# Order in which the attention-branch rows are split into high and low parts during the conv-branch units on ScalarE and VectorE

A Trainium2 kernel in raw Bass, reviewed for correctness before it was run.

## The reference

~~~python
import jax, jax.numpy as jnp
from jax import lax
import numpy as np
D_MODEL = 2048
BATCH = 1
SEQ = 512
DEPTH = 1
DEC_BATCH = 8
DEC_SEQ = 1
PAST_LEN = 2048
PAGE_SIZE = 128
N_HEADS = 16
N_KV_HEADS = 2
HEAD_DIM = 64
GROUP = N_HEADS // N_KV_HEADS
ATTN_WIDTH = N_HEADS * HEAD_DIM
KV_WIDTH = N_KV_HEADS * HEAD_DIM
WINDOW = 128
BLOCK = WINDOW
ROPE_THETA = 10000.0
CONV_WIDTH = D_MODEL // 2
CONV_K = 3
D_FF = 5632
PLE_DIM = 256
RMS_EPS = 1e-6
IN_COLS = ATTN_WIDTH + 2 * KV_WIDTH + 3 * CONV_WIDTH + 2 * D_MODEL
kernel_name = "hybrid_swa_sink_shortconv_convffn_step"
def rmsnorm(x, g):
    xf = x.astype(jnp.float32)
    y = xf * lax.rsqrt(jnp.mean(xf * xf, axis=-1, keepdims=True) + RMS_EPS)
    return (y * g.astype(jnp.float32)).astype(x.dtype)
def rope(x, pos):
    half = HEAD_DIM // 2
    inv = ROPE_THETA ** (-jnp.arange(half, dtype=jnp.float32) / half)
    ang = pos.astype(jnp.float32)[:, None] * inv[None, :]
    cos = jnp.cos(ang)[None, :, None, :]
    sin = jnp.sin(ang)[None, :, None, :]
    xf = x.astype(jnp.float32)
    x1, x2 = xf[..., :half], xf[..., half:]
    return jnp.concatenate([x1 * cos - x2 * sin, x2 * cos + x1 * sin], axis=-1).astype(x.dtype)
def causal_dwconv(u, prev, w):
    full = jnp.concatenate([prev.astype(u.dtype), u], axis=1)
    T = u.shape[1]
    out = w[0] * full[:, 0:T]
    for k in range(1, CONV_K):
        out = out + w[k] * full[:, k:k + T]
    return out, full[:, -(CONV_K - 1):]
def sink_attention(q, k, v, mask, sinks):
    scale = HEAD_DIM ** -0.5
    s = jnp.einsum('nbqkgd,nbckd->nbkgqc', q, k).astype(jnp.float32) * scale
    s = jnp.where(mask[None, :, None, None], s, -jnp.inf)
    sink = sinks.astype(jnp.float32).reshape(N_KV_HEADS, GROUP)[None, None, :, :, None, None]
    sink = jnp.broadcast_to(sink, s.shape[:-1] + (1,))
    pr = jax.nn.softmax(jnp.concatenate([s, sink], axis=-1), axis=-1)[..., :-1]
    return jnp.einsum('nbkgqc,nbckd->nbqkgd', pr.astype(v.dtype), v)
def window_attention_prompt(q, k, v, sinks):
    N, T = q.shape[:2]
    nb = T // BLOCK
    qb = q.reshape(N, nb, BLOCK, N_KV_HEADS, GROUP, HEAD_DIM)
    kb = k.reshape(N, nb, BLOCK, N_KV_HEADS, HEAD_DIM)
    vb = v.reshape(N, nb, BLOCK, N_KV_HEADS, HEAD_DIM)
    def with_prev(xb):
        prev = jnp.pad(xb[:, :-1], ((0, 0), (1, 0), (0, 0), (0, 0), (0, 0)))
        return jnp.concatenate([prev, xb], axis=2)
    qi = jnp.arange(BLOCK)[:, None]
    ci = jnp.arange(2 * BLOCK)[None, :]
    rel = BLOCK + qi - ci
    band = (rel >= 0) & (rel < WINDOW)
    blk = jnp.arange(nb)[:, None, None]
    mask = band[None] & ((blk > 0) | (ci >= BLOCK)[None])
    o = sink_attention(qb, with_prev(kb), with_prev(vb), mask, sinks)
    return o.reshape(N, T, ATTN_WIDTH)
def window_attention_sample(q, k, v, buf_k, buf_v, sinks):
    N, T = q.shape[:2]
    kf = jnp.concatenate([buf_k.astype(k.dtype), k], axis=1)
    vf = jnp.concatenate([buf_v.astype(v.dtype), v], axis=1)
    qpos = PAST_LEN + jnp.arange(T)
    kpos = PAST_LEN - WINDOW + jnp.arange(WINDOW + T)
    rel = qpos[:, None] - kpos[None, :]
    mask = ((rel >= 0) & (rel < WINDOW))[None]
    o = sink_attention(q.reshape(N, 1, T, N_KV_HEADS, GROUP, HEAD_DIM), kf[:, None], vf[:, None], mask, sinks)
    return o.reshape(N, T, ATTN_WIDTH), kf[:, -WINDOW:], vf[:, -WINDOW:]
def layer(x, p, pos, prev_k, prev_v, prev_conv, prev_ffn, w, prompt):
    (g_mix_pre, g_mix_post, g_ffn_pre, g_ffn_post, w_in, sinks, conv_w, w_attn_branch,
     w_conv_branch, b_gate, w_o, w_ffn_up, ffn_conv_w, ffn_conv_b, w_ffn_down, w_ple, w_ple_gate) = w
    N, T = x.shape[:2]
    h = rmsnorm(x, g_mix_pre)
    proj = h @ w_in
    splits = [ATTN_WIDTH, ATTN_WIDTH + KV_WIDTH, ATTN_WIDTH + 2 * KV_WIDTH,
              ATTN_WIDTH + 2 * KV_WIDTH + CONV_WIDTH, ATTN_WIDTH + 2 * KV_WIDTH + 2 * CONV_WIDTH,
              ATTN_WIDTH + 2 * KV_WIDTH + 3 * CONV_WIDTH, ATTN_WIDTH + 2 * KV_WIDTH + 3 * CONV_WIDTH + D_MODEL]
    q, k, v, cb, cc, cu, ga, gb = jnp.split(proj, splits, axis=-1)
    q = rope(q.reshape(N, T, N_HEADS, HEAD_DIM), pos)
    k = rope(k.reshape(N, T, N_KV_HEADS, HEAD_DIM), pos)
    v = v.reshape(N, T, N_KV_HEADS, HEAD_DIM)
    if prompt:
        a = window_attention_prompt(q, k, v, sinks)
        new_k, new_v = k[:, -WINDOW:], v[:, -WINDOW:]
        prev_conv = jnp.zeros((N, CONV_K - 1, CONV_WIDTH), x.dtype)
        prev_ffn = jnp.zeros((N, CONV_K - 1, D_FF), x.dtype)
    else:
        a, new_k, new_v = window_attention_sample(q, k, v, prev_k, prev_v, sinks)
    conv_out, new_conv = causal_dwconv(cc * cu, prev_conv, conv_w)
    b_out = cb * conv_out
    branch_a = a @ w_attn_branch
    branch_b = b_out @ w_conv_branch
    merged = jax.nn.sigmoid(ga + b_gate[0]) * branch_a + jax.nn.sigmoid(gb + b_gate[1]) * branch_b
    x = x + rmsnorm(merged @ w_o, g_mix_post)
    h2 = rmsnorm(x, g_ffn_pre)
    up, gt = jnp.split(h2 @ w_ffn_up, 2, axis=-1)
    uc, new_ffn = causal_dwconv(up, prev_ffn, ffn_conv_w)
    f = (jax.nn.gelu(uc + ffn_conv_b, approximate=True) * gt) @ w_ffn_down
    x = x + rmsnorm(f, g_ffn_post)
    x = x + jax.nn.sigmoid(x @ w_ple_gate) * (p @ w_ple)
    return x, new_k, new_v, new_conv, new_ffn
def setup_inputs(seed: int = 0) -> dict:
    key = jax.random.key(seed)
    ks = jax.random.split(key, 26)
    f32 = jnp.float32
    def nrm(k, shape, scale=1.0):
        return jax.random.normal(k, shape, f32) * scale
    def gain(k):
        return 1.0 + 0.05 * jax.random.normal(k, (DEPTH, D_MODEL), f32)
    return {
        "x_prompt": nrm(ks[0], (BATCH, SEQ, D_MODEL)),
        "x_sample": nrm(ks[1], (DEC_BATCH, DEC_SEQ, D_MODEL)),
        "state_attn_k": nrm(ks[2], (DEPTH, DEC_BATCH, WINDOW, N_KV_HEADS, HEAD_DIM)),
        "state_attn_v": nrm(ks[3], (DEPTH, DEC_BATCH, WINDOW, N_KV_HEADS, HEAD_DIM)),
        "state_conv": nrm(ks[4], (DEPTH, DEC_BATCH, CONV_K - 1, CONV_WIDTH)),
        "state_ffn_conv": nrm(ks[5], (DEPTH, DEC_BATCH, CONV_K - 1, D_FF)),
        "p_prompt": nrm(ks[6], (DEPTH, BATCH, SEQ, PLE_DIM)),
        "p_sample": nrm(ks[7], (DEPTH, DEC_BATCH, DEC_SEQ, PLE_DIM)),
        "norm_mix_pre": gain(ks[8]),
        "norm_mix_post": gain(ks[9]),
        "norm_ffn_pre": gain(ks[10]),
        "norm_ffn_post": gain(ks[11]),
        "w_in": nrm(ks[12], (DEPTH, D_MODEL, IN_COLS), D_MODEL ** -0.5),
        "attn_sinks": nrm(ks[13], (DEPTH, N_HEADS), 0.5),
        "conv_w": nrm(ks[14], (DEPTH, CONV_K, CONV_WIDTH), CONV_K ** -0.5),
        "w_attn_branch": nrm(ks[15], (DEPTH, ATTN_WIDTH, D_MODEL), ATTN_WIDTH ** -0.5),
        "w_conv_branch": nrm(ks[16], (DEPTH, CONV_WIDTH, D_MODEL), CONV_WIDTH ** -0.5),
        "b_gate": nrm(ks[17], (DEPTH, 2, D_MODEL), 0.02),
        "w_o": nrm(ks[18], (DEPTH, D_MODEL, D_MODEL), D_MODEL ** -0.5),
        "w_ffn_up": nrm(ks[19], (DEPTH, D_MODEL, 2 * D_FF), D_MODEL ** -0.5),
        "ffn_conv_w": nrm(ks[20], (DEPTH, CONV_K, D_FF), CONV_K ** -0.5),
        "ffn_conv_b": nrm(ks[21], (DEPTH, D_FF), 0.02),
        "w_ffn_down": nrm(ks[22], (DEPTH, D_FF, D_MODEL), D_FF ** -0.5),
        "w_ple": nrm(ks[23], (DEPTH, PLE_DIM, D_MODEL), PLE_DIM ** -0.5),
        "w_ple_gate": nrm(ks[24], (DEPTH, D_MODEL, D_MODEL), D_MODEL ** -0.5),
    }
def reference(x_prompt, x_sample, state_attn_k, state_attn_v, state_conv, state_ffn_conv,
              p_prompt, p_sample, norm_mix_pre, norm_mix_post, norm_ffn_pre, norm_ffn_post,
              w_in, attn_sinks, conv_w, w_attn_branch, w_conv_branch, b_gate, w_o,
              w_ffn_up, ffn_conv_w, ffn_conv_b, w_ffn_down, w_ple, w_ple_gate):
    pos_prompt = jnp.arange(SEQ, dtype=jnp.int32)
    pos_sample = PAST_LEN + jnp.arange(DEC_SEQ, dtype=jnp.int32)
    xp, xs = x_prompt, x_sample
    kp_l, vp_l, cp_l, fp_l = [], [], [], []
    ks_l, vs_l, cs_l, fs_l = [], [], [], []
    for i in range(DEPTH):
        w = (norm_mix_pre[i], norm_mix_post[i], norm_ffn_pre[i], norm_ffn_post[i], w_in[i],
             attn_sinks[i], conv_w[i], w_attn_branch[i], w_conv_branch[i], b_gate[i], w_o[i],
             w_ffn_up[i], ffn_conv_w[i], ffn_conv_b[i], w_ffn_down[i], w_ple[i], w_ple_gate[i])
        xp, kp, vp, cp, fp = layer(xp, p_prompt[i], pos_prompt, None, None, None, None, w, True)
        xs, kss, vss, css, fss = layer(xs, p_sample[i], pos_sample, state_attn_k[i], state_attn_v[i],
                                       state_conv[i], state_ffn_conv[i], w, False)
        kp_l.append(kp); vp_l.append(vp); cp_l.append(cp); fp_l.append(fp)
        ks_l.append(kss); vs_l.append(vss); cs_l.append(css); fs_l.append(fss)
    new_k_p = jnp.stack(kp_l, 0)
    new_v_p = jnp.stack(vp_l, 0)
    new_c_p = jnp.stack(cp_l, 0)
    new_f_p = jnp.stack(fp_l, 0)
    new_k_s = jnp.stack(ks_l, 0)
    new_v_s = jnp.stack(vs_l, 0)
    new_c_s = jnp.stack(cs_l, 0)
    new_f_s = jnp.stack(fs_l, 0)
    return (xp, xs, new_k_p, new_v_p, new_c_p, new_f_p, new_k_s, new_v_s, new_c_s, new_f_s)
_drawn_inputs = setup_inputs
def setup_inputs(seed=0):
    import zlib
    import numpy as np
    out = dict(_drawn_inputs(seed))
    spreads = {}
    factors = {'attn_sinks': 8.0, 'b_gate': 8.0, 'ffn_conv_b': 5.062}
    for name, (base, spread) in spreads.items():
        noise = np.random.default_rng([zlib.crc32(name.encode()), seed]).standard_normal(out[name].shape)
        drawn = base * np.exp(spread * noise) if base else spread * noise
        out[name] = __import__('jax').numpy.asarray(drawn.astype(out[name].dtype))
    for name, factor in factors.items():
        out[name] = (out[name] * factor).astype(out[name].dtype)
    return out
~~~

## The kernel before

This version deadlocked:

~~~text
DeadlockException: Deadlock detected!
simulate(): machine quiescent with 8 timeline(s) still parked — deadlock:
  core 0 I-16210: parked on SemWait { wait: SyncWait { sync_type: semaphore, id: 192, ant_name: Some("s4_done"), wait_mode: sem_ge_imm, wait_value: Some(70), wait_reg: None }, receive_overhead_ns: 8 }
  core 0 I-16212: parked on DeviceAcquire { device: Engine { engine: Activation, component: WAIT_STAGE }, role: OTHER, parts: DeviceParts { mask: 65535, mode: 0 } }
  core 0 I-16214: parked on DeviceAcquire { device: Engine { engine: Activation, component: WAIT_STAGE }, role: OTHER, parts: DeviceParts { mask: 65535, mode: 0 } }
  core 0 I-23859: parked on SemWait { wait: SyncWait { sync_type: semaphore, id: 172, ant_name: Some("br_hi_rdy"), wait_mode: sem_ge_imm, wait_value: Some(14), wait_reg: None }, receive_overhead_ns: 7 }
  core 0 I-23861: parked on DeviceAcquire { device: Engine { engine: DVE, component: WAIT_STAGE }, role: OTHER, parts: DeviceParts { mask: 65535, mode: 0 } }
  core 0 I-30583: parked on SemWait { wait: SyncWait { sync_type: semaphore, id: 195, ant_name: Some("v_used"), wait_mode: sem_ge_imm, wait_value: Some(540), wait_reg: None }, receive_overhead_ns: 8 }
  core 0 I-622: parked on SemWait { wait: SyncWait { sync_type: semaphore, id: 194, ant_name: Some("v_lo_rdy"), wait_mode: sem_ge_imm, wait_value: Some(482), wait_reg: None }, receive_overhead_ns: 0 }
[cut]
~~~

Parts that the change does not touch are left out, as marked.

~~~python
from contextlib import ExitStack
import concourse.bass as bass
from concourse import mybir
import numpy as np
P = 128
D = 2048
KD = D // P
TP, TS = 512, 8
T = TP + TS
HALF = T // 2
HD, NH, NKV, GRP = 64, 16, 2, 8
KA = NH * HD // P
FF = 5632
KF = FF // P
PLE = 256
KP = PLE // P
BLK = 128
NB = TP // BLK
EPS = 1e-6
SCALE = HD ** -0.5
KH = 8
U_Q, U_CONV, U_SIG = 2, 6, 18
U_BR = 32
U_O = U_BR + KD // 2
U_UP = U_O + KD // 2
U_DOWN = U_UP + KF
DOWN_NK = (8, 8, 6)
U_GATE = U_DOWN + 8 * 3
U_END = U_GATE + KD // 2
SETS = ((0, U_BR, 8), (U_O, 8, 8), (U_UP, KF, 8),
        (U_DOWN, 8, 8), (U_DOWN + 8, 8, 8), (U_DOWN + 16, 8, 6), (U_GATE, 8, 8))
NBR = 2 * KD
PLAIN = (0, U_UP, U_GATE)
BR_H = 14 * U_BR + 7 * (U_O - U_BR)
PLE_H = BR_H + 2 * KD + 14 * (U_UP - U_O)
NPH = 8
R_CONV = U_BR + 1
R_BR = R_CONV + KD // 4
R_PLE = R_BR + KD // 4 + KD // 2
NR = R_PLE + 1 + U_END - U_UP
# ... lines 41 to 44 left out
ATT = {U_CONV + 7: 0, U_CONV + 10: 1, **{U_SIG + n: n + 2 for n in range(14)}}
LAST = max(ATT)
def first_key(n):
    return BLK if n < 4 else 0
TURN = {u + 1: n for u, n in ATT.items() if u != LAST}
STORING = [u for u in range(U_BR) if kind(u) in "qgB"]
# ... lines 51 to 70 left out
C_MIXPRE, C_MIXPOST, C_FFNPRE, C_FFNPOST = 0, KD, 2 * KD, 3 * KD
C_CONVW = 4 * KD
C_BGATE = C_CONVW + 3 * KA
C_FCONVW = C_BGATE + 2 * KD
C_FCONVB = C_FCONVW + 3 * KF
NCHAN = C_FCONVB + KF
def build(nc, sstream, x_in, p_in, chan_in, sinkp_in, sinks_in, cstate_in, fstate_in,
# ... lines 78 to 80 left out
    ALU, ACT, AX = mybir.AluOpType, mybir.ActivationFunctionType, mybir.AxisListType
    with ExitStack() as ctx:
# ... lines 83 to 90 left out
        XB = T * 4
        HB = KH * HALF * 4
# ... lines 93 to 114 left out
        SLOTS = ("11", "12", "21", "A", "E", "4", "6")
# ... lines 116 to 121 left out
        KC = KA // 2
# ... lines 123 to 159 left out
        SR = 3 * 32 + GRP
# ... lines 161 to 209 left out
        cs_s = sub("cs_s", [P, KA, TS])
        o[0] = max(o[0], r_c + XB)
        chan = sub("chan", [P, NCHAN])
        ones = sub("ones", [P, P])
# ... lines 214 to 222 left out
        def scratch(name, shape):
            return nc.dram_tensor(name, shape, f32, kind="Internal").ap()
# ... lines 225 to 232 left out
        pair = [ctx.enter_context(nc.psum_tensor(f"pair{i}", [P, 2, 512], f32)) for i in range(4)]
        bank = [pair[2][:, 0, :], pair[2][:, 1, :], pair[3][:, 0, :], pair[3][:, 1, :]]
        def keys_of(g, j):
            return bank[g].rearrange("p (v j s) -> p v j s", v=2, j=2)[:, :, j, :]
        def previous(g):
            return keys_of(g, 0)
        def current(g):
            return keys_of(g, 1)
        def both(i):
            return pair[i][:, :, 0:HALF]
        def two(ap):
            return ap.rearrange("p (h t) -> p h t", h=2)
        def set_of(u):
            return max(s for s, (u0, _, _) in enumerate(SETS) if u >= u0)
        def is_first(u):
            return u == SETS[set_of(u)][0]
        def is_last(u):
            return u == U_END - 1 or is_first(u + 1)
        def nk_of(u):
            return SETS[set_of(u)][2]
        def square_of(u, m):
            return (0, 4 * (u - U_O) + m) if u < U_UP else (1, 4 * (u - U_DOWN - 16) + m)
        def added_squares(phase, n):
            return 32 * phase + 1 + n
        def is_second(u):
            return u > 0 and is_first(u - 1)
        def earlier(u, s=None):
            return sum(p <= (u if s is None else SETS[s][0]) for p in PLAIN)
        S_GATE = len(SETS) - 1
        def early_split(s):
            return s in (1, 3, 4, 5)
        def in_fp32(u, j):
            return is_first(u) or is_second(u) and (j >= 5 or not early_split(set_of(u)))
        def low_order(s):
            return (0, 3, 1, 5, 2, 4, 6) if s == S_GATE else (0, 1, 2, 3, 4, 5, 6)
        def by_dma(u):
            return 2 <= u < U_CONV + 2 or U_BR <= u < U_O or u > U_O and u not in PLAIN
        def sums_of(u, h):
            if u < U_BR:
                return 2 * (u - earlier(u)) + h + 1
            if u < U_O:
                return sums_of(U_BR - 1, 1) + u - U_BR + 1
            return sums_of(U_O - 1, 0) + 2 * (u - U_O - earlier(u) + earlier(U_O)) + h + 1
        def summed(u):
            return sum(by_dma(w) for w in range(u + 1))
        def sum_ready_1(eng, u, h):
            if by_dma(u):
                eng.wait_ge(s1_dma, 32 * summed(u))
            else:
                eng.wait_ge(s1_done, 2 * sum(not by_dma(w) for w in range(1, u)) + h + 1)
        def split_of(units):
            return [(u, j, h) for u in units for j in range(7) if not in_fp32(u, j) for h in range(2)]
        SPLIT = [("first", i, 0) for i in range(8)] + split_of(range(U_BR))
        SPLIT += [(u, j, u % 2) for u in range(U_BR, U_O) for j in range(7)]
        BR_S = len(SPLIT)
        SPLIT += [("br", m, h) for m in range(KD) for h in range(2)]
        SPLIT += split_of(range(U_O, U_UP))
        PLE_S = len(SPLIT)
        SPLIT += [("ple", i, 0) for i in range(NPH)]
        SPLIT += split_of(range(U_UP, U_END))
        place = {x: n for n, x in enumerate(SPLIT)}
        def s_of(u, j, h=0):
            return place[u, j, h]
        def rows_used(k):
            return k - 1
        def used_by(n):
            u, j, h = SPLIT[n]
            if u == "first":
                return rows_used(4 * (j // 2) + 3) - 1
            if u == "br":
                return BR_H + 2 * j + h
            return PLE_H + j if u == "ple" else h_of(u, j, h)
        def split_src(n):
            u, j, h = SPLIT[n]
            if u == "first":
                r, q = r_of(0), 2 * (j % 2) + j // 4
                return r, q, s_raw[r % 2][q][:, (j // 2 % 2) * 4 * P:(j // 2 % 2 + 1) * 4 * P]
            if u == "br":
                r, q = R_BR + j // 4, j % 4
                return r, q, s_raw[r % 2][q][:, h * 4 * P:(h + 1) * 4 * P]
            if u == "ple":
                r, q = R_PLE, j // 2
                return r, q, s_raw[r % 2][q][:, (j % 2) * 4 * P:(j % 2 + 1) * 4 * P]
            return r_of(u), {0: 0, 3: 1, 6: 3}.get(j), w_src(u, j, h)
        def w_src(u, j, h):
            raw = s_raw[r_of(u) % 2]
            src = (raw[0], s_one, raw[0], raw[1], raw[2], raw[1], raw[3])[j]
            n = nk_of(u) // 2 * P
            return src[:, h * n:(h + 1) * n]
        def x_tile(k):
            return raw4[:, 0:2, k, :] if k < KH else raw4[:, 2:4, k - KH, :]
        HOLDS = [("11", "12", t2, "21", "4", b22, "6")
                 for t2, b22 in (("E", "A"), ("E", "A"), ("E", "A"), ("E", "A"), ("E", "A"),
                                 ("E", "A"), ("A", "E"))]
        FORM_AT = {0: 0, 3: 1, 5: 2, 4: 3, 1: 4, 2: 5, 6: 6}
        CONV_FORM_AT = {0: 0, 1: 1, 3: 2, 5: 3, 2: 4, 4: 5, 6: 6}
        def halved(u):
            return u == "br" or isinstance(u, int) and U_BR <= u < U_O
        def of_form(s):
            return s if s < 3 else s - 3
        def f_tile(t):
            c = min(t // 16, 2)
            upper, k = divmod(t - 16 * c, DOWN_NK[c])
            return bool(upper), k, 8 * c + k
        def uppers(t):
            return sum(f_tile(w)[0] for w in range(t))
        def lowers(t):
            return t - uppers(t)
        def halves(s, h):
            kh = SETS[s][2] // 2
            return slice(h * kh, (h + 1) * kh)
        def raw_of(s, j):
            if s == S_GATE and j in (0, 3, 5):
                k0, half = {0: (0, 0), 3: (KH, 0), 5: (KH, 1)}[j]
                return y_sb[:, k0:k0 + KH, half * HALF:(half + 1) * HALF]
            return slot_raw[HOLDS[s][j]]
        def b12_of(s):
            return y_sb[:, 0:KH, HALF:T] if s == S_GATE else slot_raw["12"]
        def lo_of(s, j):
            return slot_lo[HOLDS[s][j]]
        def slot_free(eng, s, j):
            if s == 1:
                eng.wait_ge(v_used, BR_H + (2 * KD if j == 6 else 0))
            elif s:
                before = HOLDS[s - 1].index(HOLDS[s][j])
                eng.wait_ge(v_used, h_of(SETS[s][0] - 1, before, 1) + 1)
        def sem(name):
            return ctx.enter_context(nc.semaphore(name))
        chan_ready = sem("chan_ready")
        tab_ready = sem("tab_ready")
        p_ready = sem("p_ready")
        X_PARTS = ((0, 1), (1, 2), (2, 4), (4, 6), (6, 8), (8, 10), (10, 12), (12, 14), (14, 16))
        x_part = [sem(f"x_part{i}") for i in range(len(X_PARTS))]
        kv_first = sem("kv_first")
        bias_half = sem("bias_half")
        sq_ready = sem("sq_ready")
        sq_added = sem("sq_added")
        x_rdy = sem("x_rdy")
        x_hi_rdy = sem("x_hi_rdy")
        x_lo_rdy = sem("x_lo_rdy")
        g_first = sem("g_first")
        kv_used = sem("kv_used")
        kv_out = sem("kv_out")
        h_rdy = sem("h_rdy")
        sum_ready = sem("sum_ready")
        xsq_summed = sem("xsq_summed")
        half_sum_rdy = sem("half_sum_rdy")
        root_rdy = sem("root_rdy")
        dve_step = sem("dve_step")
        pool_set = sem("pool_set")
        rope_in = [sem(f"rope_in{i}") for i in range(2)]
        rope_sin = sem("rope_sin")
        rope_cos = sem("rope_cos")
        rope_done = sem("rope_done")
        qs_rdy = sem("qs_rdy")
        h_stored = [sem(f"h_stored{i}") for i in range(2)]
        v_turned = sem("v_turned")
        v_stored = sem("v_stored")
        state_done = sem("state_done")
        k_placed = sem("k_placed")
        kc_in = sem("kc_in")
        sample_pe = sem("sample_pe")
        sample_act = sem("sample_act")
        sample_dve = sem("sample_dve")
        as_rdy = sem("as_rdy")
        as_stored = sem("as_stored")
        z_rdy = sem("z_rdy")
        cv_tap = sem("cv_tap")
        cv_rdy = sem("cv_rdy")
        b_rdy = sem("b_rdy")
        cf_rdy = sem("cf_rdy")
        cf_stored = sem("cf_stored")
        gate_rdy = sem("gate_rdy")
        mask_ready = sem("mask_ready")
        wrapped = sem("wrapped")
        q_in = [sem(f"q_in{i}") for i in range(2)]
        sc_ready = sem("sc_ready")
        m_ready = sem("m_ready")
        e_ready = sem("e_ready")
        prob_ready = sem("prob_ready")
        pT_ready = sem("pT_ready")
        pT_out = sem("pT_out")
        pv_ready = sem("pv_ready")
        a_rdy = sem("a_rdy")
        a_stored = [sem(f"a_stored{i}") for i in range(2)]
        br_in = [sem(f"br_in{i}") for i in range(4)]
        br_hi_rdy = sem("br_hi_rdy")
        br_rdy = sem("br_rdy")
        g_rd = [sem(f"g_rd{i}") for i in range(2)]
        br_free = sem("br_free")
        merged_ready = sem("merged_ready")
        sq_h_rdy = sem("sq_h_rdy")
# ... lines 425 to 478 left out
        def _(sp):
# ... lines 480 to 595 left out
            PIECES = (("11", 0, 0), ("12", 0, 1), ("21", 1, 0), ("22", 1, 1))
# ... lines 597 to 1093 left out
        def _(act):
# ... lines 1095 to 1129 left out
            for i, (a, b) in enumerate(X_PARTS):
                act.wait_ge(x_part[i], 16 if i < 2 or b % KH == 0 else 48)
                for k in range(a, b):
                    nc.scalar.activation(x_tile(k), two(x_raw[:, k, :]), ACT.Copy,
                                         scale=chan[:, C_MIXPRE + k:C_MIXPRE + k + 1]).then_inc(x_rdy, 1)
                    if k >= 2:
                        act.wait_ge(sq_added, max(k - 2, 1))
                    nc.scalar.activation(sq_a[k % 2][:, :], x_raw[:, k, :], ACT.Square)\
                      .then_inc(sq_ready, 1)
# ... lines 1139 to 1274 left out
            def y_square(u, m):
                phase, n = square_of(u, m)
                if phase or n >= 2:
                    act.wait_ge(sq_h_added, added_squares(phase, max(n - 1, 0)))
                i = (u - U_O) if u < U_UP else (u - U_DOWN - 16)
                act.wait_ge((c11_out, c22_out, c12_out, c21_out)[m], u + 1)
# ... lines 1281 to 1336 left out
                act.wait_ge(pv_ready, n + 1)
                if n >= 2:
                    act.wait_ge(a_stored[n % 2], 16 * (n // 2))
                nc.scalar.activation(a_st[n % 2][:, :, :],
                                     bank[2][:, 0:256].rearrange("p (v s) -> p v s", v=2),
                                     ACT.Copy).then_inc(a_rdy, 1)
            def conv_first(m):
                for n in range(2):
                    act.wait_ge(z_rdy, 2 * m + n + 1)
                    if m:
                        act.wait_ge(cf_stored, 16 * m)
                    c = C_CONVW + 2 * KA + 2 * m + n
                    nc.scalar.activation(cv[n][:, 0:TP], d_h[(U_CONV + 3 * m + 1) % 2][:, n, 0:TP],
                                         ACT.Copy, scale=chan[:, c:c + 1]).then_inc(cv_tap, 1)
            def sample_scaled():
                act.wait_ge(sample_pe, 2)
                act.wait_ge(pool_set, 5)
                for r in (64, 96):
                    nc.scalar.activation(ss_sb[r:r + GRP, :, :],
                                         bank[2][r:r + GRP, :].rearrange("p (n s) -> p n s", n=TS // 2),
                                         ACT.Copy, scale=SCALE).then_inc(sample_act, 1)
            def sample_exp():
                act.wait_ge(sample_dve, 2)
                nc.scalar.activation(ss_sb[:, :, :], ss_sb[:, :, :], ACT.Exp).then_inc(sample_act, 1)
                nc.scalar.activation(small[0:SR, 2, 0:4], small[0:SR, 1, 0:4], ACT.Exp)\
                  .then_inc(sample_act, 1)
            def h_evac(u, i):
                d, k = d_h[u % 2], kind(u)
                late = 7 if u == 1 else 0
                if i == 0 and 1 < u < U_CONV + 3:
                    fourth(u - 1, d_h[(u - 1) % 2][:, 1, 0:HALF])
                if u and kind(u - 1) == "g" and i - late in (0, 1):
                    sigmoid_g(u - 1, i - late)
                if i == (0 if is_first(u) else 1):
                    if stores_before(u):
                        act.wait_ge(h_stored[u % 2], 16 * stores_before(u))
                    if k == "B":
                        act.wait_ge(z_rdy, 2 * ((u - U_CONV) // 3) + 2)
                    if U_CONV + 3 <= u <= U_SIG + 1 and kind(u - 2) == "u":
                        act.wait_ge(cv_rdy, 2 * ((u - 2 - U_CONV) // 3) + 1)
                    copied(u, 0, d[:, 0, 0:HALF], r1_out)
                if i == 3:
                    if U_CONV + 3 <= u <= U_SIG + 1 and kind(u - 2) == "u":
                        act.wait_ge(cv_rdy, 2 * ((u - 2 - U_CONV) // 3) + 2)
                    copied(u, 1, d[:, 1, HALF:T], r5_out)
                if i == 5:
                    copied(u, 2, d[:, 0, HALF:T], r2_out)
                if k == "B" and i == 2:
                    conv_first((u - U_CONV) // 3)
                if u == U_CONV + 3 and i == 4:
                    sample_scaled()
                if u == U_CONV + 3 and i == 7:
                    sample_exp()
                if u in TURN and i == 9:
                    attention_out(TURN[u])
                if u in ATT and i == 3:
                    exponentials(ATT[u])
                if u == LAST and i in (6, 8, 10, 11):
                    cf_high({6: 0, 8: 1, 10: 2, 11: 3}[i])
                if u == LAST and i == 12:
                    attention_out(ATT[u])
                if u == LAST and i == 13:
                    cf_high(4)
                    cf_high(5)
            def cf_high(j):
                act.wait_ge(op_in[j], 16)
                nc.scalar.activation(cf_hi[j][:, :, :], cf_raw[j][:, :, :], ACT.Copy).then_inc(br_hi_rdy, 1)
            d = d_h[0]
            plain_unit(0, d[:, 0, 0:HALF], d[:, 0, HALF:T], d[:, 1, HALF:T], d[:, 1, 0:HALF])
            by(0, h_evac)
            def br_high(k):
                act.wait_ge(br_in[k // 2], 16)
                act.wait_ge(v_used, h_of(U_BR - 1, 6, 1) + 1)
                nc.scalar.activation(br_hi(k), br_raw[:, k, :], ACT.Copy)\
                  .then_inc(br_hi_rdy, 1)
            def conv_unit(u):
                n = s_of(u, 0, u % 2)
                m = 2 * (u - U_BR)
                for j in range(7):
                    if j == 0:
                        copied(u, 0, x_tile(m)[:, 0, :], r1_out)
                    if j == 1:
                        copied(u, 1, x_tile(m + 1)[:, 1, :], r5_out)
                    if j == 2:
                        copied(u, 2, x_tile(m)[:, 1, :], r2_out)
                    if j == 6:
                        fourth(u, x_tile(m + 1)[:, 0, :])
                    v_high(n + j + 4)
                    if u == U_BR and j == 0:
                        cf_high(6)
                    if u == U_BR and j in (3, 4):
                        sigmoid_g(U_BR - 1, j - 3)
                    if u == U_BR and j == 5:
                        warm(ACT.Sqrt, 2)
                    if u > U_BR + 1 and (j == 4 or j == 5 and u > U_O - 3):
                        br_high(u - U_BR - 2 if j == 4 else u - U_BR)
            for u in range(U_BR, U_O):
                conv_unit(u)
            for m in range(KD - 2):
                v_high(BR_S + 2 * m + 4)
                v_high(BR_S + 2 * m + 5)
            by(1, wo_evac)
            half_root(0, 1)
            y_square(U_UP - 1, 3)
            half_root(0, 0)
            def ple_evac(t):
                if t % 2 == 0:
                    act.wait_ge(ple_done, t // 2 + 1)
                else:
                    act.wait_ge(v_used, PLE_H + t // 2 + 1)
                if t < 4:
                    act.wait_ge(v_used, h_of(U_UP - 1, 6, 1) + 1)
                nc.scalar.activation(two(ple_sb[:, t, :]), both((3, 1, 0)[t % 3]), ACT.Copy)\
                  .then_inc(ple_free, 1)
            def square_x(n):
                act.wait_ge(xn_rdy, n + 1)
                if n == 0:
                    act.wait_ge(v_used, h_of(U_UP - 1, 6, 1) + 1)
                if 7 <= n < 13:
                    act.wait_ge(xsq_summed, n - 6)
                if n >= 13:
                    act.wait_ge(sq_added, KD - 1 + max(n - 13, 1))
                nc.scalar.activation(sq_x[n % 7][:, :], y_sb[:, n, :], ACT.Square)\
                  .then_inc(sq_ready, 1)
            def raw_row(n):
                act.wait_ge(xn_rdy, n + 1)
                nc.scalar.activation(x_tile(n), two(y_sb[:, n, :]), ACT.Copy,
                                     scale=chan[:, C_FFNPRE + n:C_FFNPRE + n + 1]).then_inc(u_rdy, 1)
            def ple_out(t):
                ple_evac(t)
                if t in (1, 3, 5, 7):
                    v_high(PLE_S + 4 + t // 2)
            tiles_before = {0: (0, 1, 2, 3), 1: (4,), 2: (5,), 3: (6,), 4: (7, 8), 5: (9,), 7: (10,),
                            8: (11,), 9: (12,), 10: (13,), 11: (14,)}
            for n in range(11):
                for t in tiles_before.get(n, ()):
                    ple_out(t)
                raw_row(n)
                square_x(n)
            ple_out(14)
            raw_row(11)
            ple_out(15)
            square_x(11)
            raw_row(12)
            raw_row(13)
            for n in range(12, KD):
                square_x(n)
            root(1)
            warm(ACT.Gelu_apprx_tanh, 3)
            def gelu(t):
                act.wait_ge(fconv_ready, t + 1)
                if t:
                    act.wait_ge(f_ready, t)
                nc.scalar.activation(ge[:, :], fcv[:, :], ACT.Gelu_apprx_tanh,
                                     bias=chan[:, C_FCONVB + t:C_FCONVB + t + 1])\
                  .then_inc(gelu_ready, 1)
            def tap(t):
                u = U_UP + t
                act.wait_ge(c11_out, u + 1)
                act.wait_ge(c12_out, u + 1)
                if t == 0:
                    act.wait_ge(u_late, 3)
                nc.scalar.activation(fcv[:, 0:TP], fzb[t % 2][:, 0:TP], ACT.Copy,
                                     scale=chan[:, C_FCONVW + t:C_FCONVW + t + 1]).then_inc(conv_tap, 1)
            def up_evac(u, i):
                t = u - U_UP
                z = fzb[u % 2]
                late = 6 if t == 1 else 0
                if i == late and t:
                    tap(t - 1)
                if i == (0 if is_first(u) else 1):
                    if t >= 2:
                        act.wait_ge(fconv_ready, t - 1)
                    copied(u, 0, z[:, 2:2 + HALF], r1_out)
                if i == 3:
                    if t >= 2:
                        act.wait_ge(f_ready, t - 1)
                    copied(u, 1, g_half[u % 2][:, :], r5_out)
                if i == 4 + late and t:
                    gelu(t - 1)
                if i == 5:
                    copied(u, 2, z[:, 2 + HALF:2 + T], r2_out)
            act.wait_ge(x_stored[2], 16)
            act.wait_ge(x_stored[3], 16)
            plain_unit(2, fzb[0][:, 2:2 + HALF], fzb[0][:, 2 + HALF:2 + T], g_half[0][:, :], None)
            by(2, up_evac)
            def first_down(u, i):
                if u == U_DOWN and i == 0:
                    tap(KF - 1)
                if u == U_DOWN and i == 5:
                    gelu(KF - 1)
# ... lines 1528 to 1580 left out
        def _(dve):
# ... lines 1582 to 1678 left out
            def sample_max():
# ... lines 1680 to 1686 left out
                dve.wait_ge(sample_act, 2)
                st.done(dve.tensor_reduce(sm[:, 0, :], ss_sb[:, :, :], AX.X, ALU.max))
                st.wait()
                st.done(dve.tensor_scalar(sm[:, 0, :], sm[:, 0, :], sinks[0:SR, :], None, ALU.max))
                st.wait()
                dve.tensor_scalar(sm[:, 1, :], sm[:, 0, :], -1.0, sinks[0:SR, :], ALU.mult, ALU.add)\
# ... lines 1693 to 1722 left out
            def shifts(n):
                w = n % 4
                sk = sinkp[:, 4 * w:4 * w + 4]
                for g in range(NKV):
                    dve.wait_ge(wrapped, 2 * n + g + 1)
                    st.done(dve.tensor_reduce(small[:, 0, 2 * g:2 * g + 2], current(g), AX.X, ALU.max))
                st.wait()
                st.done(dve.scalar_tensor_tensor(out=small[:, 0, 0:4], in0=small[:, 0, 0:4], scalar=SCALE,
                                                 in1=sk, op0=ALU.mult, op1=ALU.max))
                st.wait()
                st.done(dve.tensor_scalar(small[:, 1, 0:4], small[:, 0, 0:4], -1.0, None, ALU.mult))
# ... lines 1734 to 1804 left out
            def cf_low(j):
                dve.wait_ge(br_hi_rdy, j + 1)
                dve.tensor_tensor(cf_lo[j][:, :, :], cf_raw[j][:, :, :],
                                  cf_hi[j][:, :, :].bitcast(f32), ALU.subtract).then_inc(br_rdy, 1)
            def br_low(k):
                dve.wait_ge(br_hi_rdy, 7 + k + 1)
                dve.tensor_tensor(br_lo[:, k, :], br_raw[:, k, :],
# ... lines 1812 to 1853 left out
            def rows_done(u, k):
                dve.wait_ge(v_used, h_of(u, 0) + max(k - 1, 1))
            def first_free(s, j):
                if s == 0:
# ... lines 1858 to 2156 left out
                        turn_q(KA)
                    if i == 8:
                        place_k()
                if k == "B":
                    m = (u - U_CONV) // 3
                    if i in (0, 1):
                        conv_z(m, i)
                    if i == 3:
                        conv_tap1(m, 0)
                    if i == 6:
                        conv_tap0(m, 0)
                if u and kind(u - 1) == "B":
                    m = (u - 1 - U_CONV) // 3
                    if i == 0:
                        conv_tap1(m, 1)
                    if i == 1:
                        conv_tap0(m, 1)
                    if i in (2, 3):
                        conv_b(m, i - 2)
                    if 4 <= i <= 7:
                        conv_form(m, (1, 2, 4, 6)[i - 4])
                if u == U_CONV + 3:
                    if i == 3:
                        sample_max()
                    if i == 10:
                        sample_prob()
                if u == U_CONV + 4:
                    if i == 3:
                        sample_turned()
                    if i == 8:
                        sample_out()
                if u in TURN and i == 3:
                    turned(TURN[u])
                if u == LAST and i == 10:
                    turned(ATT[u])
                if u in ATT:
                    if i in (0, 1):
                        wrap(ATT[u], i)
                    if i == 2:
                        shifts(ATT[u])
                    if i == 6:
                        probabilities(ATT[u])
                sums(u, i, d[:, 0, 0:HALF], d[:, 0, HALF:T], d[:, 1, HALF:T])
                if u == LAST and i in (7, 9, 11, 12):
                    cf_low({7: 0, 9: 1, 11: 2, 12: 3}[i])
                if i == 13 and not 0 < u < U_CONV + 2:
                    produced(u, 6)
                    dve.tensor_copy(d[:, 1, 0:HALF], x_bank(u)).then_inc(c21_out, 1)
                if u == LAST and i == 13:
                    cf_low(4)
            v_low(2)
            v_low(3)
            st.wait()
            for k in range(KH):
                h_row(k)
            for k in range(KH, KH + 4):
                x_low(k)
            v_low(4)
            v_low(5)
            dve.wait_ge(h_rdy, KH)
            both_halves(t1, 0)
            for k in range(KH + 4, KD):
                x_low(k)
            v_low(6)
            v_low(7)
            for k in range(KH, KD):
                h_row(k)
            dve.wait_ge(h_rdy, KD)
            by(0, h_evac)
            def conv_gated(m):
                u = U_BR + m // 2
                for e in ((c11_out, c12_out), (c22_out, c21_out))[m % 2]:
                    dve.wait_ge(e, u + 1)
                dve.wait_ge(g_rd[m % 2], 16 * (m // 2 + 1))
                dve.scalar_tensor_tensor(out=x_tile(m), in0=two(g_in[m % 2][:, :]), scalar=1.0, in1=x_tile(m),
                                         op0=ALU.add, op1=ALU.mult).then_inc(br_free, 1)
            def conv_unit(u):
                n, h = s_of(u, 0, u % 2), u % 2
                m = 2 * (u - U_BR)
                for j in range(7):
                    if j in (3, 4, 5):
                        sums(u, 2 * j + 1, x_tile(m)[:, 0, :], x_tile(m)[:, 1, :], x_tile(m + 1)[:, 1, :])
                    if j == 0:
                        s4(u, h)
                    if j == 4 and u + 1 < U_O:
                        s2(u + 1, 1 - h)
                    v_low(n + j + 4)
                    if u == U_BR and j in (0, 1):
                        cf_low(5 + j)
                    if u > U_BR and j in (1, 2):
                        conv_gated(m - 3 + j)
                    if j == 3 and u + 1 < U_O:
                        loaded(u + 1, 2)
                        s3(u + 1, 1 - h)
                    if u > U_BR + 1 and (j == 5 or j == 6 and u > U_O - 3):
                        br_low(u - U_BR - 2 if j == 5 else u - U_BR)
            def branch(m):
                dve.wait_ge(v_used, BR_H + 2 * m + 2)
                dve.wait_ge(g_rd[m % 2], 16 * (KD // 2 + m // 2 + 1))
                row, g = x_tile(m), two(g_in[m % 2][:, :])
                if m:
                    dve.wait_ge(merged_ready, m)
                dve.scalar_tensor_tensor(out=two(ma_sb[:, :]), in0=g, scalar=1.0, in1=both(2 + m % 2),
                                         op0=ALU.add, op1=ALU.mult).then_inc(br_free, 1)
                dve.wait_ge(br_free, KD + m + 1)
                dve.tensor_tensor(row, row, two(ma_sb[:, :]), ALU.add).then_inc(merged_ready, 1)
            for u in range(U_BR, U_O):
                conv_unit(u)
            conv_gated(KD - 2)
            conv_gated(KD - 1)
            for m in range(KD):
                branch(m)
                if m + 2 < KD:
                    v_low(BR_S + 2 * m + 4)
                    v_low(BR_S + 2 * m + 5)
                if m == KH + 1:
                    dve.wait_ge(merged_ready, KH)
                    both_halves(t1, 1)
                if m == KH + 4:
                    dve.wait_ge(merged_ready, KH + 4)
                    t2(1, 0)
                    t3(1, 0)
                if m == KD - 2:
                    both_halves(s1, U_O)
                    both_halves(s3, U_O)
            dve.wait_ge(merged_ready, KD)
            def wo_evac(u, i):
                y_evac(False, True)(u, i)
                if u == U_UP - 1 and i == 9:
                    p_low()
            by(1, wo_evac)
            def new_x(gain, turn, after={}):
                def product(k):
                    dve.scalar_tensor_tensor(out=y_sb[:, k, :], in0=y_sb[:, k, :],
                                             scalar=chan[:, gain + k:gain + k + 1], in1=rstd[:, :],
                                             op0=ALU.mult, op1=ALU.mult).then_inc(xu_rdy, 1)
                def add(k):
                    if k % KH == 0:
                        for t in (2 * (k // KH), 2 * (k // KH) + 1):
                            dve.wait_ge(op_in[t], 64 * turn + 32)
                    dve.wait_ge(xu_rdy, KD * turn + k + 1)
                    dve.tensor_tensor(two(y_sb[:, k, :]), two(y_sb[:, k, :]), x_tile(k), ALU.add)\
                       .then_inc(xn_rdy, 1)
                product(0)
                add(0)
                product(1)
                for k in range(2, KD):
                    product(k)
                    add(k - 1)
                    if k in after:
                        after[k]()
                add(KD - 1)
            half_invert(2, 1)
            half_invert(3, 0)
            st.wait()
            new_x(C_MIXPOST, 0, {2: lambda: v_low(PLE_S + 4), 4: lambda: v_low(PLE_S + 5),
                                 6: lambda: v_low(PLE_S + 6), 8: lambda: v_low(PLE_S + 7)})
            def late_row(n):
                dve.wait_ge(xn_rdy, n + 1)
                dve.tensor_scalar(x_tile(n), two(y_sb[:, n, :]), chan[:, C_FFNPRE + n:C_FFNPRE + n + 1],
                                  None, ALU.mult).then_inc(u_late, 1)
            def square_add(n):
                dve.wait_ge(sq_ready, KD + n + 1)
                if n > 7:
                    dve.wait_ge(sq_added, KD - 1 + n - 7)
                dve.tensor_tensor(sq_sum[:, :], sq_x[6][:, :] if n == 7 else sq_sum[:, :], sq_x[n % 7][:, :],
                                  ALU.add).then_inc(sq_added, 1)
            late_row(KD - 2)
            late_row(KD - 1)
            for n in range(7, KD):
                square_add(n)
            invert(4)
            st.wait()
            def conv(t, step):
                z = fzb[t % 2]
                def w(n):
                    c = C_FCONVW + n * KF + t
                    return chan[:, c:c + 1]
                if step == 0:
                    if t == 0:
                        dve.wait_ge(u_late, 3)
                    dve.wait_ge(c11_out, U_UP + t + 1)
                    dve.wait_ge(c12_out, U_UP + t + 1)
                    if t:
                        dve.wait_ge(gelu_ready, t)
                    dve.scalar_tensor_tensor(out=fcv[:, TP:T], in0=z[:, TP + 2:T + 2], scalar=w(2),
                                             in1=fs_s[:, t, :], op0=ALU.mult, op1=ALU.add)\
                       .then_inc(conv_step, 1)
                    dve.tensor_copy(ftail[:, t, :], z[:, TP:T + 2])
                if step == 1:
                    dve.wait_ge(conv_tap, t + 1)
# ... lines 2348 to 2584 left out
def kernel(**inputs):
# ... lines 2586 to 2651 left out
    rots = np.stack([np.tile(np.cos(ang), (4, 1)),
                     np.tile(np.concatenate([-np.sin(ang), np.sin(ang)]), (2, 1))]).astype(f)
# ... lines 2654 to 2667 left out
    for name, a in feeds.items():
        arrays[f"in_{name}"] = np.ascontiguousarray(a)
        args.append(nc.dram_tensor(f"in_{name}", list(a.shape), mybir.dt.from_np(a.dtype),
                                   kind="ExternalInput").ap())
    for name, shape in outs.items():
        args.append(nc.dram_tensor(f"out_{name}", list(shape), mybir.dt.float32,
# ... lines 2674 to 2692 left out
~~~

## The change

The eight rows of the attention branch are split into a rounded high part on ScalarE and a low remainder on VectorE while the conv-branch units run. One row goes in each of four units and two rows in each of the last two. A shared helper `rows_split(u)` gives the first row of a unit, so both engines walk the rows in ascending order and the cumulative counter `br_hi_rdy` matches the row number that `br_low` waits for.

~~~diff
--- before.py
+++ after.py
@@ -325,8 +325,10 @@
                  for t2, b22 in (("E", "A"), ("E", "A"), ("E", "A"), ("E", "A"), ("E", "A"),
                                  ("E", "A"), ("A", "E"))]
         FORM_AT = {0: 0, 3: 1, 5: 2, 4: 3, 1: 4, 2: 5, 6: 6}
         CONV_FORM_AT = {0: 0, 1: 1, 3: 2, 5: 3, 2: 4, 4: 5, 6: 6}
+        def rows_split(u):
+            return u - U_BR - 2 + max(u - U_O + 2, 0)
         def halved(u):
             return u == "br" or isinstance(u, int) and U_BR <= u < U_O
         def of_form(s):
             return s if s < 3 else s - 3
@@ -1428,9 +1430,9 @@
                         sigmoid_g(U_BR - 1, j - 3)
                     if u == U_BR and j == 5:
                         warm(ACT.Sqrt, 2)
                     if u > U_BR + 1 and (j == 4 or j == 5 and u > U_O - 3):
-                        br_high(u - U_BR - 2 if j == 4 else u - U_BR)
+                        br_high(rows_split(u) + j - 4)
             for u in range(U_BR, U_O):
                 conv_unit(u)
             for m in range(KD - 2):
                 v_high(BR_S + 2 * m + 4)
@@ -2248,9 +2250,9 @@
                     if j == 3 and u + 1 < U_O:
                         loaded(u + 1, 2)
                         s3(u + 1, 1 - h)
                     if u > U_BR + 1 and (j == 5 or j == 6 and u > U_O - 3):
-                        br_low(u - U_BR - 2 if j == 5 else u - U_BR)
+                        br_low(rows_split(u) + j - 5)
             def branch(m):
                 dve.wait_ge(v_used, BR_H + 2 * m + 2)
                 dve.wait_ge(g_rd[m % 2], 16 * (KD // 2 + m // 2 + 1))
                 row, g = x_tile(m), two(g_in[m % 2][:, :])
~~~

## The check

The check is the build for the chip, then a run in the instruction-level simulator with its race detector on. The run must end, and the outputs must be finite and agree with the reference within bounds. The ways it can end:

A. it passes
B. a data race: two accesses to the same memory (SBUF, PSUM or DRAM) that nothing orders, a PSUM bank conflict among them
C. a semaphore race: a wait that different increments can meet, or an increment or clear that is not ordered with a wait and can change what the wait sees
D. deadlock or hang: instructions wait on each other for ever, whether the build finds the cycle, the simulator stops, or the run times out
E. NaN or inf turns up in an output or on the way
F. wrong values: finite, but they differ from the reference by more than the check allows
G. a read of memory that was never written or still holds another tile's data, or an access out of bounds
H. the build refuses the kernel: no space, an operand or instruction that the hardware rules do not allow, or a check of the builder such as low-precision accumulation
I. the chip stops the program with an error

## The review, before the run

**The earlier stop.** With `KD = 16`, `U_BR = 32` and `U_O = 40`, the guard `u > U_BR + 1 and (j == 4 or j == 5 and u > U_O - 3)` gives one row in units 34 to 37 and two in units 38 and 39. The old index gave rows 0, 1, 2, 3, then 4 and 6, then 5 and 7.

`br_low(k)` waits for `br_hi_rdy >= 7 + k + 1`, so row 6 needed 14. At that point ScalarE had made 7 (`cf_high`) + 6 = 13 increments. The 14th was in unit 39 at j = 4. ScalarE was held earlier in that unit, on `s4_done >= 70`. `sums_of(39, 1)` is 62 + 8 = 70, which VectorE posts from `s4(u, h)` at j = 0 of unit 39, behind the stuck `br_low(6)`. The parked list shows exactly this pair of waits.

**The new index.** `rows_split(u) = u - 34 + max(u - 38, 0)` gives 0, 1, 2, 3, 4, 6 for units 34 to 39. ScalarE adds `j - 4` and VectorE adds `j - 5`. Both therefore walk 0, 1, 2, 3, (4, 5), (6, 7). Every row occurs once and none exceeds 7.

**`br_hi_rdy`.** `cf_high` runs for 0 to 3, then 4 and 5 at `LAST`, then 6 at unit 32, j = 0. That is seven increments before the first `br_high`. After `br_high(k)` the count is 8 + k, exactly the value `br_low(k)` waits for. All increments come from one in-order engine, so no other increment can meet the wait. Safe.

**Cross-engine cycle.** `br_low(5)` at unit 38, j = 6 needs `br_high(5)` at unit 38, j = 5. The old run already took ScalarE past that point. VectorE then reaches `s4(39, 1)`, which releases ScalarE. `br_low(6)` and `br_low(7)` each trail their producer by one step of j. ScalarE's `v_high` at unit 39, j = 4 is split row 485. It needs weights and a free stationary slot, and shows no dependence on a later VectorE step.

**`br_in`.** Row 5 uses `br_in[2]`, already waited on by row 4. Rows 6 and 7 use `br_in[3]`, now waited on later than before. The old ScalarE stream had already passed that wait at unit 38. No load is asked for earlier than it was.

**Buffers.** `br_hi(k)` is guarded for every k by the same wait, `v_used >= h_of(U_BR - 1, 6, 1) + 1`. Writing row 5 one unit earlier therefore needs no new guard. `br_lo[:, k, :]` is written after `br_hi_rdy`, so it inherits that order. `br_rdy` still reaches 7 + 8 = 15, now in row order, which suits a consumer that counts either per row or in total.

**Split rows.** `BR_S` = 8 + 420 + 56 = 484. The conv units cover rows 432 to 487 at an offset of 4. The branch loops cover 488 to 515. There is no gap and no double split.

**Branch tail.** `br_free` is 16 after the gated conv rows, and `branch(m)` waits for `KD + m + 1` after its own increment. `ma_sb` is guarded by `merged_ready >= m`. `s1(U_O)` runs at m = 14, after VectorE has split every br row, so round 39 has left the raw buffer that round 41 shares. Safe as far as shown.

**Numerics, shapes, build.** The same instructions run on the same operand shapes; only the row order differs. Each row's difference is independent, so values cannot change. Nothing new bears on space or operand rules.

**Least trust.** The deadlocked run never executed the branch phase after unit 39. The SP stream that loads `g_in` and the later weight rounds is not shown, nor are the TensorE waits for PSUM pairs 2 and 3. A badly placed wait there, between `g_rd` loads and raw-buffer reuse, could stop the machine again or leave a race. The visible counts give no sign of it.

Chances: A 0.68, B 0.08, C 0.02, D 0.11, E 0.02, F 0.05, G 0.02, H 0.01, I 0.01.

Forecast: A.

## The result

The version passed the check. It also gave the right result on a Trainium2 chip.

## Why

The two runs differ only in the order in which the attention-branch rows are split. The earlier order stopped and the new order ends with the right values, so the order decides.

**How the earlier order closed a ring.** With `U_BR = 32` and `U_O = 40`, the old index walked rows 0, 1, 2, 3 in units 34 to 37, then 4 and 6 in unit 38, then 5 and 7 in unit 39. `br_low(k)` waits for a cumulative count, `dve.wait_ge(br_hi_rdy, 7 + k + 1)`.

- VectorE, code order: `br_low(6)` at unit 38, j = 6, then `s4(u, h)` at unit 39, j = 0.
- ScalarE, code order: the wait `s4_done >= 70` early in unit 39, then the 14th increment of `br_hi_rdy`, from `br_high(5)` at j = 4 of that unit.

ScalarE had made 7 `cf_high` increments plus 6 row increments, 13 in all, and `br_low(6)` asked for 14. VectorE waited for ScalarE's `br_high(5)`. ScalarE waited for VectorE's `s4`, queued behind `br_low(6)`. The parked list has both values, 14 and 70.

The value 70 equals `sums_of(39, 1)`, 62 + 8. Unit 39 begins at split row 477, so its j = 0 handles row 481. The parked wait `v_lo_rdy >= 482` fits the missing low part of that row.

**Why the new order is open.** `rows_split(u)` gives 0, 1, 2, 3, 4, 6, and the second step of units 38 and 39 adds one. Rows 4 and 5 fall in unit 38, rows 6 and 7 in unit 39. After `br_high(k)` the count is 8 + k, which is what `br_low(k)` asks for. In the printed code one in-order engine makes every increment, so a count names one row.

Each `br_low` also sits one step of j behind its `br_high`. In VectorE's order `v_low(n + j + 4)` comes just before `br_low`; in ScalarE's, `v_high(n + j + 4)` of that same step comes after the `br_high`. If `v_low` waits for its own row's high part, as the split needs, the new wait is already met by then and adds no edge between the engines.

**Buffers.** Row 5 is split one unit earlier and row 6 one unit later. `act.wait_ge(v_used, h_of(U_BR - 1, 6, 1) + 1)` guards `br_hi(k)` with the same value for every k, so row 5 needs no new guard. `act.wait_ge(br_in[k // 2], 16)` puts row 5 on the load row 4 already waited for.

**Small slips that would break it (not run).**

- The new index on ScalarE alone leaves `br_low(6)` at unit 38 asking for 14 while the count is 13: the same ring.
- The new index on VectorE alone lets `br_low(5)` at unit 38 pass on the 13th increment, which belongs to `br_high(6)`. The high part of row 5 would not yet have been written.
- `max(u - U_O + 1, 0)` gives rows 4, 5, 5, 6. The total is still 15, but row 7 is never split.

**Not settled.** The runs do not show how much slack the branch phase has, nor whether it needs the rows in ascending order beyond this one counter. That the `s4_done` wait sits in `v_high` at j = 1 is read from the row arithmetic, not reported by the tool.

## On a chip

A simulator pass leaves open the PSUM data and written-bits that a chip inherits from the kernel run before, which the Trainium skill's page "PSUM — Partial Sum Buffer" says persist across executes. The diff touches no matmul, and the reported chip run gave the right result; no run from another starting state is reported.

## The review in hindsight

The forecast was right. The deciding step was the count: seven `cf_high` increments, then "After `br_high(k)` the count is 8 + k, exactly the value `br_low(k)` waits for", together with the row list 0 to 7 computed for both engines. It also explained the earlier stop with the two values in the parked list.

One gap is real. "ScalarE was held earlier in that unit, on `s4_done >= 70`" puts the wait before j = 4 without naming its step or giving a reason. The explanation depends on that place: in `conv_unit`, `fourth` comes at j = 6, after both `br_high` calls, and a wait there would have left the 14th increment already made. The row arithmetic points to j = 1, which handles row 482.

A stronger argument for the absence of a new cycle was also available. `v_low` precedes `br_low` in each step, and its partner `v_high` on ScalarE follows the matching `br_high`.

## What to carry to other kernels

When one engine waits on a cumulative semaphore for item k, list the order in which the other engine produces the items and check that the count after item k is the value waited for. If it is not, even when both engines walk the items in the same order, the wait may reach for a later increment, and two in-order engines can close a ring through another semaphore; or it may pass before item k has been made. Change the order on both engines through one shared expression, and evaluate it for every trip to see that each item occurs once.
